# A change to a kernel

A Trainium2 kernel in Tile for eight cores. Each change is traced through the code before it is run; then its result is given, and at the end why.

## The inputs

From the reference program:

~~~python
D_MODEL = 1024
BATCH = 1
SEQ = 256
DEPTH = 1
NSA_HEADS = 8
NSA_KV_GROUPS = 2
NSA_HPG = NSA_HEADS // NSA_KV_GROUPS
NSA_HEAD_DIM = 64
NSA_WIDTH = NSA_HEADS * NSA_HEAD_DIM
NSA_KV_WIDTH = NSA_KV_GROUPS * NSA_HEAD_DIM
CMP_BLK = 32
CMP_STRIDE = 16
CMP_HID = 256
SEL_BLK = 64
N_SEL = 16
WINDOW = 512
Q_BLK = 128
ROPE_THETA = 10000.0
GDN_HEADS = 4
GDN_HEAD_DIM = 128
GDN_WIDTH = GDN_HEADS * GDN_HEAD_DIM
CONV_K = 4
GDN_CHUNK = 64
MIX_WIDTH = NSA_WIDTH + GDN_WIDTH
IN_SPLITS = (NSA_WIDTH, 6 * NSA_KV_WIDTH, 3 * NSA_HEADS, 3 * GDN_WIDTH, GDN_WIDTH, GDN_HEADS, GDN_HEADS)
IN_COLS = NSA_WIDTH + 6 * NSA_KV_WIDTH + 3 * NSA_HEADS + 4 * GDN_WIDTH + 2 * GDN_HEADS
PEER_HEADS = 8
PEER_TOPK = 16
N_KEYS = 128
N_EXPERTS = N_KEYS * N_KEYS
PEER_DKEY = 256
PEER_TBLK = 128
NEG_INF = -1e30
FORCE = 1e4
kernel_name = 'hybrid_nsa_gdn_peer'
_drawn_inputs = setup_float32
def setup_float32(seed: int = 0) -> dict:
    key = jax.random.key(0)
    ks = jax.random.split(key, 20)
    f32 = jnp.float32
    nrm = lambda k, shape, s: jax.random.normal(k, shape, f32) * s
    dt = jnp.exp(jax.random.uniform(ks[10], (DEPTH, GDN_HEADS), f32, math.log(1e-3), math.log(1e-1)))
    return {
        'x': nrm(ks[0], (BATCH, SEQ, D_MODEL), 1.0),
        'attn_norm': 1.0 + nrm(ks[1], (DEPTH, D_MODEL), 0.02),
        'w_in': nrm(ks[2], (DEPTH, D_MODEL, IN_COLS), D_MODEL ** -0.5),
        'nsa_q_gain': 1.0 + nrm(ks[3], (DEPTH, NSA_HEAD_DIM), 0.02),
        'nsa_k_gain': 1.0 + nrm(ks[4], (DEPTH, 3, NSA_HEAD_DIM), 0.02),
        'cmp_pos': nrm(ks[5], (DEPTH, 2, CMP_BLK, NSA_HEAD_DIM), 0.1),
        'cmp_w1': nrm(ks[6], (DEPTH, 2, CMP_BLK * NSA_HEAD_DIM, CMP_HID), (CMP_BLK * NSA_HEAD_DIM) ** -0.5),
        'cmp_w2': nrm(ks[7], (DEPTH, 2, CMP_HID, NSA_HEAD_DIM), CMP_HID ** -0.5),
        'gdn_conv': nrm(ks[8], (DEPTH, CONV_K, 3 * GDN_WIDTH), CONV_K ** -0.5),
        'gdn_a_log': jnp.log(jax.random.uniform(ks[9], (DEPTH, GDN_HEADS), f32, 1.0, 16.0)),
        'gdn_dt_bias': dt + jnp.log(-jnp.expm1(-dt)),
        'gdn_out_gain': 1.0 + nrm(ks[11], (DEPTH, GDN_HEAD_DIM), 0.02),
        'w_out': nrm(ks[12], (DEPTH, MIX_WIDTH, D_MODEL), MIX_WIDTH ** -0.5),
        'ffn_norm': 1.0 + nrm(ks[13], (DEPTH, D_MODEL), 0.02),
        'peer_w_query': nrm(ks[14], (DEPTH, D_MODEL, PEER_HEADS * PEER_DKEY), D_MODEL ** -0.5),
        'peer_subkeys': nrm(ks[15], (DEPTH, 2, N_KEYS, PEER_DKEY // 2), (PEER_DKEY // 2) ** -0.5),
        'peer_u': nrm(ks[16], (DEPTH, N_EXPERTS, D_MODEL), D_MODEL ** -0.5),
        'peer_v': nrm(ks[17], (DEPTH, N_EXPERTS, D_MODEL), 0.5),
    }
def setup_float32(seed=0):
    import zlib
    import numpy as np
    out = dict(_drawn_inputs(seed))
    spreads = {}
    factors = {'nsa_q_gain': 4.114, 'nsa_k_gain': 4.711}
    for name, (base, spread) in spreads.items():
        noise = np.random.default_rng([zlib.crc32(name.encode()), seed]).standard_normal(out[name].shape)
        drawn = base * np.exp(spread * noise) if base else spread * noise
        out[name] = jnp.asarray(drawn.astype(out[name].dtype))
    for name, factor in factors.items():
        out[name] = (out[name] * factor).astype(out[name].dtype)
    return out
def setup_inputs():
    return {k: jnp.asarray(v).astype(jnp.bfloat16) for k, v in setup_float32(0).items()}
~~~

## The kernel

This version passes the check below. Parts that the changes do not touch are left out, as marked.

~~~python
import contextlib
import math
import ml_dtypes
import numpy as np
import concourse.bass as bass
from concourse import mybir
F32 = mybir.dt.float32
BF = mybir.dt.bfloat16
F32R = mybir.dt.float32r
U16 = mybir.dt.uint16
ACT = mybir.ActivationFunctionType
ALU = mybir.AluOpType
# ... lines 13 to 22 left out
def _constants():
# ... lines 24 to 46 left out
    for tt in range(2):
        b["mc%d" % tt] = np.where((n[None] * 16 + 31 <= tt * 128 + p[:, None]) & (n[None] < 15), 0.0, NEG)
    b["bd16"] = (i // 16 == j // 16).astype(np.float32)
    for s in (32, 64, 128):
        b["lv%d" % s] = ((i // s == j // s) & (i // (s // 2) < j // (s // 2))).astype(np.float32)
    b["iota"] = np.broadcast_to(i, (128, 128)).astype(np.float32)
    def pack(d, dt):
        off, parts, at = {}, [], 0
        for k, v in d.items():
            off[k] = (at, at + v.shape[1])
            at += v.shape[1]
            parts.append(v.astype(np.float32))
# ... lines 59 to 64 stand in the diff
    out = outs[0]
    (foff, farr), (aoff, aarr), (boff, barr) = _constants()
    fdram, adram = nc.inline_tensor(farr, name="constf"), nc.inline_tensor(aarr, name="consta")
    bdram = nc.inline_tensor(barr, name="constb")
    mm = PE.matmul
    with tc.sbuf_pool(name="sb", bufs=1) as sb, tc.psum_pool(name="ps", bufs=1) as psp:
        tags = {"g8": 7, "ut": 4, "x0": 3, "x1": 3, "z0": 2, "z1": 2, "n15": 4, "oh": 2, "gx": 2, "ac": 2, "cf": 2, "pt": 2, "sh1": 1, "sh2": 2, "sh3": 1, "jx": 1}
# ... lines 72 to 76 left out
        def T(shape, dt, name, tag=None):
            pool = sb if name in keep or tag in ("g8", "ut") else phase[-1]
            if tag is None:
                return pool.tile(shape, dt, name=name)
            if tag == "t1":
                return pool.tile(shape, dt, name=name, bufs=2)
            return pool.tile(shape, dt, name=name, tag="tag_" + tag, bufs=tags[tag])
        def PS(tag, dt=F32):
            return psp.tile([128, 512 if dt == F32 else 1024], dt, name="b" + tag, tag=tag, bufs=banks[tag])
        def bc(col, n):
            return col.to_broadcast([128, n])
        def bmid(m, a):
            return m.rearrange("p (x b) -> p x b", x=1).to_broadcast([m.shape[0], a, m.shape[1]])
# ... lines 90 to 97 left out
        for tt in range(2):
            SY.dma_start(out=xt[:, tt, :], in_=xsrc[:, tt, :])
        ca = T(list(aarr.shape), BF, "ca")
        SC.dma_start(out=ca[:], in_=adram[:])
        gn = T([8, 2, 128], BF, "gn")
        SC.dma_start(out=gn[:, 0, :], in_=ins["attn_norm"][0].rearrange("(k p) -> k p", p=128))
# ... lines 104 to 106 left out
        def wl(dst, at, n):
            SY.dma_start(out=dst, in_=w_in[:, :, bass.ds(at, n)])
# ... lines 109 to 151 left out
        A = {k: ca[:, a:e] for k, (a, e) in aoff.items()}
        B = {k: cb[:, a:e] for k, (a, e) in boff.items()}
        Fc = {k: cf[:, a:e] for k, (a, e) in foff.items()}
        idb, onesb, idf = A["ident"], A["ones"], Fc["ident"]
# ... lines 156 to 165 left out
        def load_uv(lst, src, name, q):
            t = T([128, 4, 1024], BF, "%s%d" % (name, q), "g8")
            lst.append(t)
# ... lines 169 to 186 left out
        def more_v(e, q):
            if q == len(vload):
                vload.append(load_uv(v_nat, vsrc, "v", q))
# ... lines 190 to 193 left out
        GP.memset(eps[:], 1e-6)
        onec = T([128, 1], F32, "onec")
        GP.memset(onec[:], 1.0)
        mhalf = T([128, 2], F32, "mhalf")
        GP.memset(mhalf[:], -0.5)
        yy = T([128, 2, 128], BF, "yy")
        GP.memset(yy[:], 0.0)
        xc = T([128, 3, 260], F32R, "xc", "sh3")
        zf = T([128, 4], F32, "zf")
        GP.memset(zf[:], 0.0)
        for m in range(3):
            GP.tensor_copy(xc[:, m, 0:4], zf[:])
# ... lines 206 to 208 left out
        def weave(*gens):
            live = [[next(g), i, g] for i, g in enumerate(gens)]
            while live:
                live.sort(key=lambda e: e[:2])
                e = live[0]
                try:
                    e[0] = max(e[0], next(e[2]))
                except StopIteration:
                    live.pop(0)
# ... lines 218 to 231 left out
        def heat(count):
            pw = PS("n")
            for _ in range(2 * count):
                mm(pw[:, 0:256], lhsT=warm[:, 0:128], rhs=warm[:], start=True, stop=True)
        heat(5)
        for tt in range(2):
# ... lines 238 to 244 left out
            DVE.tensor_scalar(ss[:, tt : tt + 1], ss[:, tt : tt + 1], 1.0 / 1024, 1e-6, ALU.mult, ALU.add)
            GP.tensor_tensor(r[:, tt : tt + 1], ss[:, tt : tt + 1], mhalf[:, tt : tt + 1], ALU.pow)
        for k in range(4):
            SC.activation(xgh[:, k, :], xp(k), ACT.Copy, scale=ga32[:, k : k + 1])
            DVE.tensor_scalar(xgh[:, k + 4, :], xp(k + 4), ga32[:, k + 4 : k + 5], None, ALU.mult)
        for tt in range(2):
            DVE.tensor_scalar(dgh[:, tt, :], idb, r[:, tt : tt + 1], None, ALU.mult)
            DVE.scalar_tensor_tensor(dgl[:, tt, :], idb, r[:, tt : tt + 1], dgh[:, tt, :], ALU.mult, ALU.subtract)
        heat(2)
# ... lines 254 to 258 left out
        dgw = T([128, 12, 128], F32R, "dgw", "sh1")
        kq = T([128, 2, 256], BF, "kq")
        vT = T([128, 256], BF, "vT")
        def widen(m):
            (GP if m else DVE).tensor_tensor(dgw[:, m * 4 : m * 4 + 4, :], bmid(idb, 4), bin_(cw[:, m * 4 : m * 4 + 4], 128), ALU.mult)
        def conv4(m):
            p = PS("n" if m == 2 else "a")
            for j in range(4):
# ... lines 267 to 274 stand in the diff
        for m in range(3):
            PE.transpose(p[:, 4 * m : 4 * m + 4], cwn[:, m, :], idb[0:4, 0:4])
        DVE.tensor_copy(cols[:, 8:20], p[:, 0:12])
        for m in range(3):
            widen(m)
        pr = PS("g")
        for s, dg in enumerate((dgh, dgl)):
            mm(pr[:, 0:256], lhsT=onesb, rhs=dg[:].rearrange("p a b -> p (a b)"), start=s == 0, stop=s == 1)
        SC.activation(rbc[:], pr[:, 0:256], ACT.Copy)
# ... lines 284 to 294 left out
        yy_, last = {}, {}
# ... lines 296 to 299 left out
        ogf = T([128, 2], F32, "ogf")
        onr = T([128, 128], F32R, "onr")
        GP.tensor_copy(onr[:], onesb)
# ... lines 303 to 382 stand in the diff
                c_ = slice(c * 128, c * 128 + 128)
                pd = PS("a")
# ... lines 385 to 524 stand in the diff
            for k in range(8):
                PE.transpose(p3[:, k, :], u_nat[i // 4][:, i % 4, k * 128 : k * 128 + 128], idb)
            return i, p3
        def u_keep(turn, eng):
            i, p3 = turn
            o = uT[i // 4][:, :, (i % 4) * 128 : (i % 4) * 128 + 128]
            if eng is SC:
                SC.activation(o, p3, ACT.Copy)
# ... lines 533 to 557 left out
        def hidden(ph, jj, h, half):
            j_ = slice(jj * 64, jj * 64 + 64)
            for i in range(half * 16, half * 16 + 16):
                rhs = xin[j_, 0 : 2 - jj, half].rearrange("p s (n i) -> p i s n", i=16)[:, i % 16]
                out_ = ph[:, h * 32 : h * 32 + 32 - 16 * jj].rearrange("p (s n) -> p s n", n=16)
                mm(out_, lhsT=w1[half][j_, i % 16, h * 128 : h * 128 + 128], rhs=rhs, start=i == 0, stop=i == 31)
        def gelu(ph, jj):
            j_ = slice(2 * jj, 2 * jj + 2)
# ... lines 566 to 796 stand in the diff
        rep = T([128, 128, 16], BF, "rep")
        GP.tensor_copy(rep[:], bin_(B["iota"], 16))
        mixA = T([128, 8, 256], BF, "mixA")
        with tc.collective(replica_groups=GROUPS, shared_outs=[mixA[:]], sems=1) as cc:
            inc = cc.remote_dma_broadcast_einops(mixA[:], mixT[:], remote_sem=cc.sems[0], repeat="R p t -> S p R t")
# ... lines 802 to 816 left out
        io16 = B["iota"][:, 0:16]
# ... lines 818 to 830 left out
        def scores():
            yield 61.8
            px = [PS("a"), PS("a")]
            for tt in range(2):
# ... lines 835 to 838 left out
                SC.activation(pay[tt][:, 0:128], o, ACT.Copy, scale=gfs)
                DVE.scalar_tensor_tensor(pay[tt][:, 128:256], o, gfs, pay[tt][:, 0:128], ALU.mult, ALU.subtract)
# ... lines 841 to 847 left out
            with tc.collective(replica_groups=GROUPS, shared_outs=[x2A[0][:], x2A[1][:], sA[:]], sems=3) as cc:
                pat = "R p f -> S p R f"
# ... lines 850 to 864 left out
            SC.activation(resid[:].rearrange("p a b -> p (a b)"), p[:, 0:256], ACT.Copy)
# ... lines 866 to 872 left out
            def match(tt):
# ... lines 874 to 876 left out
                SC.activation(sS[tt][:].rearrange("p a b -> p (a b)"), p[:, 0:256], ACT.Copy)
# ... lines 878 to 882 left out
            SC.activation(qrs[0][:].rearrange("p a b -> p (a b)"), pqr[0][:, 0:256], ACT.Copy)
# ... lines 884 to 887 left out
            SC.activation(qrs[1][:].rearrange("p a b -> p (a b)"), pqr[1][:, 0:256], ACT.Copy)
            yield 71.9
            match(1)
        def norm():
            yield 67.0
            DVE.tensor_reduce(r2[:], sA[:].rearrange("p r t -> p t r"), AX.X, ALU.add)
            DVE.tensor_scalar(r2[:], r2[:], 1.0 / 1024, 1e-6, ALU.mult, ALU.add)
            GP.tensor_tensor(r2[:], r2[:], mhalf[:], ALU.pow)
            for q in range(1, 4):
                vload.append(load_uv(v_nat, vsrc, "v", q))
                for h in range(2):
                    GP.tensor_copy(v_nat[q][0:1, 2 * h, 0:1], r2[0:1, 0:1])
                    vload[q](SY, h)
            for tt in range(2):
                DVE.tensor_scalar(dg2[:, tt, :], idf, r2[:, tt : tt + 1], None, ALU.mult)
# ... lines 903 to 906 left out
            SC.activation(r2b[:].rearrange("p a b -> p (a b)"), pr2[:, 0:256], ACT.Copy)
# ... lines 908 to 961 left out
        def slots(tt):
# ... lines 963 to 967 left out
            with tc.collective(replica_groups=GROUPS, shared_outs=[sli[tt][:]], sems=1, stream="t%d" % tt) as cc:
                inc = cc.remote_dma_broadcast_einops(sli[tt][:], slo[:], remote_sem=cc.sems[0], rearrange="R k q (S c) -> S (R k) q c")
# ... lines 970 to 983 left out
        def exchange(tt):
            g = gin[tt]
            with tc.collective(replica_groups=GROUPS, shared_outs=[g[:]], sems=1, stream="t%d" % tt) as cc:
                inc = cc.remote_dma_broadcast_einops(
                    g[:].rearrange("p r i t -> p r (i t)"), gsd[tt][:].rearrange("p s i t -> p s (i t)"),
                    remote_sem=cc.sems[0], rearrange="R p S f -> S p R f")
# ... lines 990 to 1057 left out
        def scatter(tt):
# ... lines 1059 to 1061 left out
            with tc.collective(replica_groups=GROUPS, shared_outs=[prt[tt][:]], sems=1, stream="t%d" % tt) as cc:
                inc = cc.remote_dma_broadcast_einops(prt[tt][:], part[:], remote_sem=cc.sems[0], rearrange="R p S f -> S p R f")
                cc.wait_inc(cc.sems[0], inc, acquire=[prt[tt][:]])
        def total(tt):
# ... lines 1066 to 1069 left out
            with tc.collective(replica_groups=GROUPS, shared_outs=[res[tt][:]], sems=1, stream="t%d" % tt) as cc:
                inc = cc.remote_dma_broadcast_einops(res[tt][:], fin[tt][:], remote_sem=cc.sems[0], repeat="R p f -> S p R f")
# ... lines 1072 to 1089 left out
~~~

## The check

Each version is built for the chip and then run in the instruction-level simulator with its race detector on. The run must end, and the outputs must be finite and agree with the reference within bounds. A version can fail by a data race, a semaphore race, a deadlock, NaN or inf, wrong values, a read of memory that it has not written, or a refusal by the build. The simulator fills memory that was never written with NaN and refuses most reads of bytes that still belong to an earlier tile. Tile gives a tile its slot at its first write; tiles of one tag take their slots in the order in which the code first writes them, while other ready work may be reordered; a deadlock over slots is found when the kernel is built. The race detector takes semaphore waits and drains, with what follows from them, as order. Queue order serves between TensorE's matmuls and transposes, except in the row-tile case below; on another engine it does not order a compute instruction's write after an earlier compute instruction's read, whatever the distance. It also counts as data races, when nothing orders them, two engines on one PSUM bank and 32-partition quadrant, reads included; two matmuls from different row tiles of one tiling mode into one bank and quadrant; and two Pool instructions in which different Q7 cores both read or both write the same 16 partitions, the cores being counted from each operand's start partition. A wait on an engine's compute instruction covers its earlier compute instructions. Most reads of SBUF or PSUM bytes last written under another tensor's name are refused, padding included.

## Change 1, to the kernel above

~~~diff
--- before.py
+++ after.py
@@ -59,6 +59,7 @@
         return off, np.ascontiguousarray(np.concatenate(parts, 1).astype(dt))
     bf = ml_dtypes.bfloat16
     return pack(f, np.float32), pack(a, bf), pack(b, bf)
+PLAN = "llllllllllllllllllllllllllllllllllllllllllllllllllllllllllllllllllllllllllllllllllllllllllvvvvvvvvvvvvvvvvvvvvvvvvvvvvvvvvvvvvvvvvvvvvvvvvvvvvvvvvvvvvvvvvvvvvvvvvvvvvvvvvvvvvvvvvvvggggggggggggggggggggggggggggggggggggggggggggggggggggggggggggggggggggggggggggggggggggggggggssssssssssssssssssssssssssssssssssssssssssssssssssssssssssssssssssssssssssssssssssssssssss000000000000000000000000000000000000000000000000000000000000000000000000000000000000000000111111111111111111111111111111111111111111111111111111111111111111111111111111111111111111tttttttttttttttttttttttttttttttttttttttttttttttttttttttttttttttttttttttttttttttttttttttttteeeeeeeeeeeeeeeeeeeeeeeeeeeeeeeeeeeeeeeeeeeeeeeeeeeeeeeeeeeeeeeeeeeeeeeeeeeeeeeeeeeeeeeeeezzzzzzzzzzzzzzzzzzzzzzzzzzzzzzzzzzzzzzzzzzzzzzzzzzzzzzzzzzzzzzzzzzzzzzzzzzzzzzzzzzzzzzzzzzyyyyyyyyyyyyyyyyyyyyyyyyyyyyyyyyyyyyyyyyyyyyyyyyyyyyyyyyyyyyyyyyyyyyyyyyyyyyyyyyyyyyyyyyyyaaaaaaaaaaaaaaaaaaaaaaaaaaaaaaaaaaaaaaaaaaaaaaaaaaaaaaaaaaaaaaaaaaaaaaaaaaaaaaaaaaaaaaaaaappppppppppppppppppppppppppppppppppppppppppppppppppppppppppppppppppppppppppppppppppppppppppqqqqqqqqqqqqqqqqqqqqqqqqqqqqqqqqqqqqqqqqqqqqqqqqqqqqqqqqqqqqqqqqqqqqqqqqqqqqqqqqqqqqqqqqqqkkkkkkkkkkkkkkkkkkkkkkkkkkkkkkkkkkkkkkkkkkkkkkkkkkkkkkkkkkkkkkkkkkkkkkkkkkkkkkkkkkkkkkkkkkccccccccccccccccccccccccccccccccccccccccccccccccccccccccccccccccccccccccccccccccccccccccccmmmmmmmmmmmmmmmmmmmmmmmmmmmmmmmmmmmmmmmmmmmmmmmmmmmmmmmmmmmmmmmmmmmmmmmmmmmmmmmmmmmmmmmmmmuuuuuuuuuuuuuuuuuuuuuuuuuuuuuuuuuuuuuuuuuuuuuuuuuuuuuuuuuuuuuuuuuuuuuuuuuuuuuuuuuuuuuuuuuunnnnnnnnnnnnnnnnnnnnnnnnnnnnnnnnnnnnnnnnnnnnnnnnnnnnnnnnnnnnnnnnnnnnnnnnnnnnnnnnnnnnnnnnnn"
 def kernel(tc, ins, outs):
     nc = tc.nc
     PE, DVE, SC, GP, SY = nc.tensor, nc.vector, nc.scalar, nc.gpsimd, nc.sync
@@ -267,8 +268,9 @@
                 mm(p[:, 0:256], lhsT=dgw[:, m * 4 + j, :], rhs=xc[:, m, j : j + 256], start=j == 0, stop=j == 3)
             return p
         def lows():
+            yield
             for k in range(8):
-                yield (18.6, 19.0, 19.7, 20.3, 20.6, 23.1, 23.5, 24.3)[k]
+                yield
                 DVE.scalar_tensor_tensor(xgl[:, k, :], xp(k), ga32[:, k : k + 1], xgh[:, k, :], ALU.mult, ALU.subtract)
         chan_proj(0)
         p = PS("g", BF)
@@ -303,80 +305,111 @@
         def quad(ps):
             return ps[:].rearrange("p (a c b) -> p a c b", a=2, c=2)
         def values():
-            yield 20.5
+            yield
             chan.append(PS("n")[:, 0:256])
             chan_proj(2)
-            heat(2)
-            yield 21.5
+            yield
             DVE.tensor_tensor(xc[:, 2, 3:259], chan[2], rbc[:], ALU.mult)
-            yield 24.8
+            yield
             p = conv4(2)
+            yield
             sv = T([128, 384], F32, "sv", "n15")
             xv = T([128, 384], F32, "xv", "n15")
-            yield 25.2
+            yield
             DVE.tensor_scalar(sv[:, 0:256], p[:, 0:256], -85.0, None, ALU.max)
+            yield
             SC.activation(xv[:, 0:256], p[:, 0:256], ACT.Copy)
-            yield 27.0
+            yield
             SC.activation(sv[:, 0:256], sv[:, 0:256], ACT.Exp, scale=-1.0)
-            yield 27.7
+            yield
             SC.activation(sv[:, 0:256], sv[:, 0:256], ACT.Ln, bias=onec[:])
-            yield 28.25
+            yield
             SC.activation(sv[:, 0:256], sv[:, 0:256], ACT.Exp, scale=-1.0)
+            yield
             GP.tensor_tensor(vT[:], sv[:, 0:256], xv[:, 0:256], ALU.mult)
+            yield
+        gd = {}
+        IT = T([128, 2, 128], BF, "IT")
+        sc3 = T([128, 4], F32, "sc3")
+        Tu = [T([128, 128], BF, "Tu%d" % c) for c in range(2)]
         def gdn():
-            yield 18.5
+            yield
+            yield
             sqb = T([128, 2, 256], BF, "sqb")
             iur = T([128, 256], F32R, "iur")
             DVE.tensor_copy(iur[:], cf[:, 0:256])
+            yield
             idr, utr = iur[:, 0:128], iur[:, 128:256]
             ab = T([128, 2, 2], F32, "ab")
             hb32 = T([128, 2], F32, "hb32")
             DVE.tensor_copy(hb32[:], hb[:])
-            yield 19.1
+            yield
             DVE.tensor_tensor(sqb[:, 0], kq[:, 0], kq[:, 0], ALU.mult)
+            yield
             for tt in range(2):
                 DVE.tensor_scalar(tok[:, tt, 192:194], pab[:, tt * 2 : tt * 2 + 2], r[:, tt : tt + 1], None, ALU.mult)
+                yield
             DVE.tensor_scalar(ab[:, 0, :], tok[:, :, 192], hb32[:, 0:1], None, ALU.add)
+            yield
             DVE.tensor_scalar(ab[:, 1, :], tok[:, :, 193], -1.0, None, ALU.mult)
+            yield
             sp = T([128, 2, 2], F32, "sp")
             DVE.scalar_tensor_tensor(sp[:], ab[:], -1.0, ab[:], ALU.mult, ALU.min)
-            yield 19.5
+            yield
             DVE.tensor_tensor(sqb[:, 1], kq[:, 1], kq[:, 1], ALU.mult)
-            heat(1)
+            yield
             pkk = PS("a")
             pk = [pkk[:, 0:256], pkk[:, 256:512]]
             for c in range(2):
                 c_ = slice(c * 128, c * 128 + 128)
                 mm(pk[c].rearrange("p (a b) -> p a b", a=2), lhsT=kq[:, 0, c_], rhs=kq[:, :, c_], start=True, stop=True)
+                yield
             pst = PS("g")
             for a in range(2):
                 for c in range(2):
                     mm(pst[:, a * 2 + c : a * 2 + c + 1], lhsT=sqb[:, a, c * 128 : c * 128 + 128], rhs=onesb[:, 0:1], start=True, stop=True)
-            yield 20.8
+                    yield
+            yield
             ea = T([128, 1], F32, "ea")
             SC.activation(sp[:], sp[:], ACT.Exp)
+            yield
             SC.activation(sp[:], sp[:], ACT.Ln, bias=onec[:])
+            yield
             SC.activation(ea[:], hb32[:, 1:2], ACT.Exp)
+            yield
             lr = T([128, 4], F32, "lr")
             SC.activation(lr[:], pst[:, 0:4], ACT.Ln, bias=eps[:])
+            yield
             DVE.scalar_tensor_tensor(sp[:], ab[:], 0.0, sp[:], ALU.max, ALU.add)
+            yield
             vv = T([128, 4, 2], F32R, "vv")
             DVE.tensor_scalar(vv[:, 0, :], sp[:, 0, :], ea[:], -1.0, ALU.mult, ALU.mult)
+            yield
             lk = T([128, 2], F32, "lk")
             DVE.tensor_scalar(vv[:, 2, :], lr[:, 0:2], 0.5, None, ALU.mult)
+            yield
             DVE.tensor_scalar(lk[:], lr[:, 0:2], -0.5, None, ALU.mult)
+            yield
             DVE.tensor_scalar(vv[:, 3, :], lr[:, 2:4], -0.5, math.log(128**-0.5), ALU.mult, ALU.add)
+            yield
             bL = T([128, 2], F32, "bL")
             DVE.scalar_tensor_tensor(vv[:, 1, :], sp[:, 1, :], -1.0, lk[:], ALU.mult, ALU.add)
+            yield
             DVE.scalar_tensor_tensor(bL[:], sp[:, 1, :], -1.0, lk[:], ALU.mult, ALU.add)
+            yield
             pgc = PS("g")
             mm(pgc[:, 0:2], lhsT=utr, rhs=vv[:, 0, :], start=True, stop=True)
+            yield
             mm(pgc[:, 2:4], lhsT=onr[:], rhs=vv[:, 0, :], start=True, stop=True)
+            yield
             gc = T([128, 4], F32, "gc")
             DVE.tensor_copy(gc[:], pgc[:, 0:4])
+            yield
             bU = T([128, 2], F32, "bU")
             DVE.tensor_tensor(bU[:], lk[:], gc[:, 0:2], ALU.subtract)
+            yield
             DVE.tensor_tensor(bL[:], bL[:], gc[:, 0:2], ALU.add)
+            yield
             Dm = T([128, 2, 3, 128], F32, "Dm")
             eg = T([128, 128], F32, "eg")
             for c in range(2):
@@ -385,140 +418,183 @@
                 nq = 3 + c
                 pd4 = pd[:, 0 : nq * 128].rearrange("p (q n) -> p q n", q=nq)
                 mm(pd4, lhsT=bc(vv[:, 0, c : c + 1], 128), rhs=bmid(utr, nq), start=True, stop=False)
+                yield
                 mm(pd4, lhsT=idb, rhs=cb[:, 0 : nq * 128].rearrange("p (q n) -> p q n", q=nq), start=False, stop=False)
+                yield
                 for q, kind in enumerate((1, 2, 3, 3)[:nq]):
                     mm(pd4[:, q], lhsT=bc(vv[:, kind, c : c + 1], 128), rhs=idr, start=False, stop=q == nq - 1)
+                    yield
                 SC.activation(Dm[:, c, 0, :], pd4[:, 0], ACT.Exp, bias=bU[:, c : c + 1])
+                yield
                 SC.activation(Dm[:, c, 1, :], pd4[:, 1], ACT.Exp, bias=bL[:, c : c + 1], scale=-1.0)
+                yield
                 SC.activation(Dm[:, c, 2, :], pd4[:, 2], ACT.Exp, bias=bU[:, c : c + 1])
+                yield
                 if c:
                     SC.activation(eg[:], pd4[:, 3], ACT.Exp)
-                yield 21.9 + 0.6 * c
-            IT = T([128, 2, 128], BF, "IT")
-            Ad, X, Al = [], [], []
-            for c in range(2):
-                yield 23.8 + 1.0 * c
-                AU = T([128, 2, 128], F32R, "AU%d" % c)
-                DVE.tensor_tensor(AU[:], bmid(pk[c][:, 0:128], 2), Dm[:, c, 0:2, :], ALU.mult)
-                ad = T([128, 2, 128], F32R, "Ad%d" % c)
-                DVE.tensor_tensor(ad[:], AU[:], bmid(B["bd16"], 2), ALU.mult)
-                x = T([128, 2, 2, 128], F32R, "X%d" % c, "x%d" % c)
-                al = {}
-                for s in (32, 64, 128):
-                    al[s] = T([128, 128], F32R, "Al%d_%d" % (s, c))
-                    GP.tensor_tensor(al[s][:], AU[:, 1], B["lv%d" % s], ALU.mult)
-                Ad.append(ad)
-                X.append(x)
-                Al.append(al)
+                    yield
+                yield
+            gd.update(bU=bU, bL=bL, gc=gc, sp=sp, Dm=Dm, pk=pk, eg=eg, sqb=sqb)
+        def inverse(c):
+            yield
+            pk, Dm = gd["pk"], gd["Dm"]
+            AU = T([128, 2, 128], F32R, "AU%d" % c)
+            DVE.tensor_tensor(AU[:], bmid(pk[c][:, 0:128], 2), Dm[:, c, 0:2, :], ALU.mult)
+            yield
+            Ad = T([128, 2, 128], F32R, "Ad%d" % c)
+            DVE.tensor_tensor(Ad[:], AU[:], bmid(B["bd16"], 2), ALU.mult)
+            yield
+            x = T([128, 2, 2, 128], F32R, "X%d" % c, "x%d" % c)
+            al = {}
+            for s in (32, 64, 128):
+                al[s] = T([128, 128], F32R, "Al%d_%d" % (s, c))
+                GP.tensor_tensor(al[s][:], AU[:, 1], B["lv%d" % s], ALU.mult)
+                yield
+            q4 = quad(PS("a"))
+            for a in range(2):
+                mm(q4[:, a, 0], lhsT=Ad[:, 1 - a], rhs=Ad[:, a], start=True, stop=True)
+                yield
+            SC.activation(x[:, :, 0, :], q4[:, :, 0], ACT.Copy)
+            yield
+            DVE.tensor_tensor(x[:, :, 1, :], bmid(idf, 2), Ad[:], ALU.subtract)
+            yield
+            DVE.tensor_tensor(IT[:, c, :], pk[c][:, 128:256], Dm[:, c, 2, :], ALU.mult)
+            yield
+            for lvl in range(3):
                 q4 = quad(PS("a"))
+                y = T([128, 2, 2, 128], F32R, "X%d" % c, "x%d" % c)
                 for a in range(2):
-                    mm(q4[:, a, 0], lhsT=Ad[c][:, 1 - a], rhs=Ad[c][:, a], start=True, stop=True)
-                SC.activation(X[c][:, :, 0, :], q4[:, :, 0], ACT.Copy)
-                DVE.tensor_tensor(x[:, :, 1, :], bmid(idf, 2), ad[:], ALU.subtract)
-                DVE.tensor_tensor(IT[:, c, :], pk[c][:, 128:256], Dm[:, c, 2, :], ALU.mult)
-            for lvl in range(3):
-                for c in range(2):
-                    yield 25.4 + 0.9 * lvl + 0.6 * c
-                    x = X[c]
-                    q4 = quad(PS("a"))
+                    if lvl < 2:
+                        mm(q4[:, a], lhsT=x[:, 1 - a, 0], rhs=x[:, a], start=True, stop=True)
+                        yield
+                    else:
+                        mm(q4[:, a, 1], lhsT=x[:, 1 - a, 0], rhs=x[:, a, 1], start=True, stop=True)
+                        yield
+                if lvl < 2:
+                    SC.activation(y[:, :, 0, :], q4[:, :, 0], ACT.Copy)
+                    yield
+                DVE.tensor_tensor(y[:, :, 1, :], x[:, :, 1, :], q4[:, :, 1], ALU.add)
+                yield
+                x = y
+            R = x[:, :, 1, :]
+            for s in (32, 64, 128):
+                pz = PS("a")
+                Z = T([128, 128], F32R, "Z%d" % c, "z%d" % c)
+                mm(pz[:, 0:128], lhsT=al[s][:], rhs=R[:, 0], start=True, stop=True)
+                yield
+                SC.activation(Z[:], pz[:, 0:128], ACT.Copy)
+                yield
+                pr = quad(PS("a"))
+                mm(pr[:, 0, 0], lhsT=R[:, 1], rhs=Z[:], start=True, stop=True)
+                yield
+                if s < 128:
+                    mm(pr[:, 1, 0], lhsT=Z[:], rhs=R[:, 1], start=True, stop=True)
+                    yield
                     y = T([128, 2, 2, 128], F32R, "X%d" % c, "x%d" % c)
-                    for a in range(2):
-                        if lvl < 2:
-                            mm(q4[:, a], lhsT=x[:, 1 - a, 0], rhs=x[:, a], start=True, stop=True)
-                        else:
-                            mm(q4[:, a, 1], lhsT=x[:, 1 - a, 0], rhs=x[:, a, 1], start=True, stop=True)
-                    if lvl < 2:
-                        SC.activation(y[:, :, 0, :], q4[:, :, 0], ACT.Copy)
-                    DVE.tensor_tensor(y[:, :, 1, :], x[:, :, 1, :], q4[:, :, 1], ALU.add)
-                    X[c] = y
-            sc3 = T([128, 4], F32, "sc3")
+                    DVE.tensor_tensor(y[:, :, 1, :], R, pr[:, :, 0], ALU.subtract)
+                    yield
+                    R = y[:, :, 1, :]
+                else:
+                    DVE.tensor_tensor(Tu[c][:], R[:, 0], pr[:, 0, 0], ALU.subtract)
+                    yield
+        def scales():
+            yield
+            bU, bL, gc, sp, eg = (gd[k] for k in ("bU", "bL", "gc", "sp", "eg"))
             DVE.tensor_tensor(sc3[:, 0:1], gc[:, 2:3], bU[:, 0:1], ALU.add)
+            yield
             DVE.tensor_copy(sc3[:, 1:2], bL[:, 1:2])
+            yield
             DVE.tensor_scalar(sc3[:, 2:4], sp[:, 1, :], -1.0, None, ALU.mult)
+            yield
             SC.activation(sc3[:], sc3[:], ACT.Exp)
-            R = [X[c][:, :, 1, :] for c in range(2)]
-            Tu = [T([128, 128], BF, "Tu%d" % c) for c in range(2)]
-            yy_["sc3"] = sc3
+            yield
             GP.tensor_tensor(qd1[:], kq[:, 1, 128:256], eg[:], ALU.mult)
-            for li, s in enumerate((32, 64, 128)):
-                for c in range(2):
-                    yield 28.0 + 1.1 * li + 0.5 * c
-                    pz = PS("a")
-                    Z = T([128, 128], F32R, "Z%d" % c, "z%d" % c)
-                    mm(pz[:, 0:128], lhsT=Al[c][s][:], rhs=R[c][:, 0], start=True, stop=True)
-                    SC.activation(Z[:], pz[:, 0:128], ACT.Copy)
-                    yield 28.4 + 1.1 * li + 0.5 * c
-                    pr = quad(PS("a"))
-                    mm(pr[:, 0, 0], lhsT=R[c][:, 1], rhs=Z[:], start=True, stop=True)
-                    if s < 128:
-                        mm(pr[:, 1, 0], lhsT=Z[:], rhs=R[c][:, 1], start=True, stop=True)
-                        y = T([128, 2, 2, 128], F32R, "X%d" % c, "x%d" % c)
-                        DVE.tensor_tensor(y[:, :, 1, :], R[c], pr[:, :, 0], ALU.subtract)
-                        R[c] = y[:, :, 1, :]
-                    else:
-                        DVE.tensor_tensor(Tu[c][:], R[c][:, 0], pr[:, 0, 0], ALU.subtract)
+            yield
+        def gdn_end():
+            yield
+            sqb = gd["sqb"]
             vn = T([128, 2, 128], BF, "vn")
             S1 = T([128, 128], BF, "S1")
             w1T = T([128, 128], BF, "w1T")
-            yield 31.5
+            yield
             pv0 = PS("a")
             mm(pv0[:, 0:128], lhsT=Tu[0][:], rhs=vb[:, 0, :], start=True, stop=True)
+            yield
             DVE.tensor_copy(vn[:, 0, :], pv0[:, 0:128])
+            yield
             pw1 = PS("a")
             mm(pw1[:, 0:128], lhsT=kb1[:], rhs=Tu[1][:], start=True, stop=True)
+            yield
             SC.activation(w1T[:], pw1[:, 0:128], ACT.Copy, scale=-1.0)
-            yield 32.2
+            yield
             pw2 = PS("a")
             mm(pw2[:, 0:128], lhsT=kd0[:], rhs=vn[:, 0, :], start=True, stop=True)
+            yield
             DVE.tensor_copy(S1[:], pw2[:, 0:128])
-            yield 32.8
+            yield
             pu1 = PS("a")
             mm(pu1[:, 0:128], lhsT=Tu[1][:], rhs=vb[:, 1, :], start=True, stop=False)
+            yield
             mm(pu1[:, 0:128], lhsT=w1T[:], rhs=S1[:], start=False, stop=True)
+            yield
             DVE.tensor_copy(vn[:, 1, :], pu1[:, 0:128])
-            yield 33.4
+            yield
             po = PS("a")
             po2 = [po[:, 0:128], po[:, 128:256]]
             mm(po2[0][:, 0:128], lhsT=IT[:, 0, :], rhs=vn[:, 0, :], start=True, stop=True)
+            yield
             mm(po2[1][:, 0:128], lhsT=qd1[:], rhs=S1[:], start=True, stop=False)
+            yield
             mm(po2[1][:, 0:128], lhsT=IT[:, 1, :], rhs=vn[:, 1, :], start=False, stop=True)
+            yield
             os_ = T([128, 2], F32, "os_")
             for c in range(2):
                 SC.activation(sqb[:, 0, c * 128 : c * 128 + 128], po2[c], ACT.Square, accum_out=os_[:, c : c + 1])
-            yield 34.2
+                yield
+            yield
             DVE.tensor_scalar(os_[:], os_[:], 1.0 / 128, 1e-6, ALU.mult, ALU.add)
+            yield
             GP.tensor_tensor(os_[:], os_[:], mhalf[:], ALU.pow)
+            yield
             yy_["po2"], yy_["os"] = po2, os_
         kd0 = T([128, 128], BF, "kd0")
         kb1 = T([128, 128], BF, "kb1")
         vb = T([128, 2, 128], BF, "vb")
         qd1 = T([128, 128], BF, "qd1")
         def turned():
-            yield 28.7
-            sc3 = yy_["sc3"]
+            yield
+            yield
             pt = PS("g", BF)
             for c in range(2):
                 c_ = slice(c * 128, c * 128 + 128)
                 PE.transpose(pt[:, c_], kq[:, 0, c_], idb)
+                yield
                 PE.transpose(pt[:, 256 + c * 128 : 384 + c * 128], vT[:, c_], idb)
+                yield
             for at, e, dst, a, s in ((29.05, DVE, vb[:, 0, :], 256, 2), (29.55, SC, kb1[:], 128, 1), (30.15, SC, kd0[:], 0, 0), (30.65, DVE, vb[:, 1, :], 384, 3)):
-                yield at
+                yield
                 if e is SC:
                     SC.activation(dst, pt[:, a : a + 128], ACT.Copy, scale=sc3[:, s : s + 1])
+                    yield
                 else:
                     DVE.tensor_scalar(dst, pt[:, a : a + 128], sc3[:, s : s + 1], None, ALU.mult)
+                    yield
         def gdn_tail():
-            yield 35.8
+            yield
             po2, os_ = yy_["po2"], yy_["os"]
             for c in range(2):
                 DVE.scalar_tensor_tensor(yy[:, c, 64:128], po2[c][:, 0:64], os_[:, c : c + 1], gz[:, c, :], ALU.mult, ALU.mult)
+                yield
             DVE.tensor_copy(ogf[64:128, 0:1], ogb[64:128, :])
+            yield
             DVE.tensor_copy(ogf[:, 1:2], gfb[:])
-            yield 36.4
+            yield
             py = PS("a", BF)
             for c in range(2):
                 PE.transpose(py[:, c * 128 : c * 128 + 128], yy[:, c, :], idb)
+                yield
             SC.activation(mixT[64:128, :], py[64:128, 0:256], ACT.Copy, scale=ogf[64:128, 0:1])
+            yield
         def u_turn(i, tag="u"):
             p = PS(tag, BF)
             p3 = p[:].rearrange("p (k e) -> p k e", k=8)
@@ -566,231 +642,308 @@
             ph3 = ph[:, 0:64].rearrange("p (h n) -> p h n", h=2)
             if jj == 0:
                 SC.activation(hs[:], ph3, ACT.Copy)
+                yield
                 for h in range(2):
                     DVE.scalar_tensor_tensor(hx[:, h, :], hs[:, h, 16:31], hs[:, h, 15:16], hs[:, h, 0:15], ALU.add, ALU.add)
+                    yield
             else:
                 for h in range(2):
                     DVE.tensor_scalar(hx[:, 2 + h, :], ph3[:, h, 0:15], ph3[:, h, 15:16], None, ALU.add)
+                    yield
             DVE.tensor_tensor(h2_[:, j_], hx[:, j_], hx[:, j_], ALU.mult)
+            yield
             DVE.tensor_scalar(h2_[:, j_], h2_[:, j_], 0.044715 * c2, c2, ALU.mult, ALU.add)
+            yield
             DVE.tensor_tensor(h3_[:, j_], h2_[:, j_], hx[:, j_], ALU.mult)
+            yield
             SC.activation(h3_[:, j_], h3_[:, j_], ACT.Exp, scale=-1.0)
+            yield
         def gelu2(jj):
             j_ = slice(2 * jj, 2 * jj + 2)
             DVE.tensor_scalar(h3_[:, j_], h3_[:, j_], 1.0, None, ALU.add)
+            yield
             DVE.reciprocal(h3_[:, j_], h3_[:, j_])
+            yield
             DVE.tensor_tensor(hg[:, j_], hx[:, j_], h3_[:, j_], ALU.mult)
+            yield
         def second(jj):
             pc = PS("u")
             for h in range(2):
                 mm(pc[0:15, 0:64], lhsT=hg[:, jj * 2 + h, :], rhs=w2f[:, jj, h, :], start=h == 0, stop=h == 1)
             return pc
         def compress_k():
-            yield 23.7
+            yield
             GP.memset(xin[:, 1, :, 240:256], 0.0)
+            yield
             pkc = PS("u")
             for s, xx in enumerate((xgh, xgl)):
                 for k in range(8):
                     if k % 4 == 0:
-                        yield 23.8 + 1.1 * s + 0.11 * k
+                        yield
                     mm(pkc[:, 0:256], lhsT=Wc[:, k, 0:128], rhs=xx[:, k, :], start=(s == 0 and k == 0), stop=(s == 1 and k == 7))
-            yield 25.9
+            yield
             kcv = T([128, 256], F32, "kcv")
             DVE.tensor_tensor(kcv[:], pkc[:, 0:256], rbc[:], ALU.mult)
-            yield 26.6
+            yield
             for h in range(2):
                 SC.activation(xin[:, 0, h, 0:240], kcv[:, h * 16 : h * 16 + 240], ACT.Copy)
+                yield
                 GP.tensor_tensor(xin[0:64, 1, h, 0:240], kcv[0:64, h * 16 : h * 16 + 240], xin[0:64, 0, h, 0:240], ALU.subtract)
-            yield 26.8
+                yield
+            yield
             p = PS("u", BF)
             PE.transpose(p[:, 0:32], cpos[:].rearrange("i j d -> i (j d)"), idb[0:32, 0:32])
+            yield
             DVE.tensor_copy(xin[:, 0, :, 240:256], p[:, 0:32].rearrange("p (h i) -> p h i", h=2))
+            yield
             GP.tensor_copy(w2f[:], w2b[:])
+            yield
             GP.tensor_tensor(cg[:, 0, :], Fc["ccos"][0:16, :], kcg[0:16, :], ALU.mult)
+            yield
             GP.tensor_tensor(cg[:, 1, :], Fc["csin"][0:16, :], kcg[0:16, :], ALU.mult)
+            yield
             ph = PS("u")
             for g in range(4):
-                yield 28.2 + 0.5 * g
+                yield
                 hidden(ph, 0, g // 2, g % 2)
-            yield 30.4
-            gelu(ph, 0)
-            yield 31.2
-            gelu2(0)
-            yield 31.9
+                yield
+            yield
+            yield from gelu(ph, 0)
+            yield
+            yield from gelu2(0)
+            yield
             pc = second(0)
-            yield 32.4
+            yield
             SC.activation(kcs[0:15, :], pc[0:15, 0:64], ACT.Square, accum_out=kss[0:15, :])
+            yield
             for a in range(2):
                 DVE.tensor_tensor(kcy[0:15, a, :], pc[0:15, 0:64], cg[0:15, a, :], ALU.mult)
+                yield
             SC.activation(kss[0:15, :], kss[0:15, :], ACT.Ln, scale=1.0 / 64, bias=eps[0:15, :])
+            yield
             SC.activation(kss[0:15, :], kss[0:15, :], ACT.Exp, scale=-0.5)
+            yield
             DVE.tensor_tensor(kcr[0:15, 0:32], kcy[0:15, 0, 0:32], kcy[0:15, 1, 32:64], ALU.subtract)
+            yield
             DVE.tensor_tensor(kcr[0:15, 32:64], kcy[0:15, 0, 32:64], kcy[0:15, 1, 0:32], ALU.add)
+            yield
             DVE.tensor_scalar(dk[0:15, 0:15], idf[0:15, 0:15], kss[0:15, :], None, ALU.mult)
-            yield 33.3
+            yield
             p = PS("g")
             mm(p[0:64, 0:15], lhsT=kcr[0:15, :], rhs=dk[0:15, 0:15], start=True, stop=True)
+            yield
             DVE.tensor_copy(kcT[:, 0:15], p[0:64, 0:15])
-            yield 35.15
+            yield
             pcs = PS("u")
             pc3 = pcs[:, 0:32].rearrange("p (t n) -> p t n", t=2)
             for tt in range(2):
                 mm(pc3[:, tt, 0:15], lhsT=qT[:, tt * 128 : tt * 128 + 128], rhs=kcT[:, 0:15], start=True, stop=False)
+                yield
                 mm(pc3[:, tt, 0:15], lhsT=idb, rhs=B["mc%d" % tt][:, 0:15], start=False, stop=True)
-            yield 35.7
+                yield
+            yield
             DVE.tensor_reduce(nm[:, :, 2], pc3[:, :, 0:15], AX.X, ALU.max, negate=True)
+            yield
             for tt in range(2):
                 last["c"] = SC.activation(Pc[:, tt, 0:15], pc3[:, tt, 0:15], ACT.Exp, bias=nm[:, tt, 2:3], accum_out=zs[:, tt, 2:3])
-            yield 36.9
+                yield
+            yield
             DVE.reciprocal(ft[:, :, 2], zs[:, :, 2])
+            yield
             DVE.tensor_tensor(ft[:, :, 2], ft[:, :, 2], gate[:, :, 0], ALU.mult)
+            yield
             DVE.tensor_tensor(ft[:, :, 2], ft[:, :, 2], Fc["anyc"], ALU.mult)
+            yield
             for tt in range(2):
                 DVE.tensor_scalar(Pcb[:, tt, 0:15], Pc[:, tt, 0:15], ft[:, tt, 2:3], None, ALU.mult)
-            yield 37.3
+                yield
+            yield
             pct = PS("u", BF)
             for tt in range(2):
                 PE.transpose(pct[0:15, tt * 128 : tt * 128 + 128], Pcb[:, tt, 0:15], idb)
-            yield 37.7
+                yield
+            yield
             DVE.tensor_copy(pcT[0:15].rearrange("p a b -> p (a b)"), pct[0:15, 0:256])
+            yield
         def compress_v():
-            yield 31.3
+            yield
             ph = PS("u")
             for g in range(4):
-                yield 31.3 + 0.45 * g
+                yield
                 hidden(ph, 1, g // 2, g % 2)
-            yield 33.6
-            gelu(ph, 1)
-            yield 34.4
-            gelu2(1)
-            yield 35.3
+                yield
+            yield
+            yield from gelu(ph, 1)
+            yield
+            yield from gelu2(1)
+            yield
             pc = second(1)
-            yield 36.2
+            yield
             SC.activation(vc[0:15, :], pc[0:15, 0:64], ACT.Copy)
+            yield
         cosg = T([128, 2, 3, 64], F32, "cosg")
         sing = T([128, 2, 3, 64], F32, "sing")
         vsw = T([128, 2, 2, 64], BF, "vsw")
         def gates():
-            yield 29.5
+            yield
+            yield
             pz = PS("u")
             for tt in range(2):
                 for k in range(8):
                     if k % 4 == 0:
-                        yield 29.6 + 0.8 * tt + 0.1 * k
+                        yield
                     mm(pz[:, tt * 195 : tt * 195 + 195], lhsT=xgh[:, k, tt * 128 : tt * 128 + 128], rhs=Wt[:, k, 194:389], start=k == 0, stop=k == 7)
-            yield 31.1
+            yield
             SC.activation(tok[:, 0, 194:389], pz[:, 0:195], ACT.Copy, scale=r[:, 0:1])
+            yield
             DVE.tensor_scalar(tok[:, 1, 194:389], pz[:, 195:390], r[:, 1:2], None, ALU.mult)
-            yield 31.6
+            yield
             SC.activation(sg[:], tok[:, :, 194:261], ACT.Exp, scale=-1.0)
+            yield
             DVE.tensor_scalar(sg[:], sg[:], 1e37, None, ALU.min)
-            yield 32.2
+            yield
             SC.activation(sg[:], sg[:], ACT.Ln, bias=onec[:])
+            yield
             SC.activation(sg[:], sg[:], ACT.Exp, scale=-1.0)
+            yield
             GP.tensor_tensor(gz[:], sg[:, :, 3:67], tok[:, :, 197:261], ALU.mult)
+            yield
             GP.tensor_copy(vsw[:].rearrange("p t a d -> p t (a d)"), tok[:, :, 261:389])
+            yield
         def attend():
+            yield
             GP.tensor_scalar(qkg[:, 0, :], qkg[:, 0, :], 0.125, None, ALU.mult)
+            yield
             for tt in range(2):
                 for nm_, dst in (("cos", cosg), ("sin", sing)):
                     GP.tensor_tensor(dst[:, tt], bmid(Fc[nm_][:, tt * 64 : tt * 64 + 64], 3), qkg[:], ALU.mult)
+                    yield
             ptok = [PS("n"), PS("n")]
             for tt in range(2):
                 t_ = slice(tt * 128, tt * 128 + 128)
                 for s in range(2):
                     for k in range(8):
                         if k % 4 == 0:
-                            yield 26.1 + 1.8 * tt + 0.9 * s + 0.11 * k
+                            yield
                         mm(ptok[tt][:, 0:192], lhsT=(xgh, xgl)[s][:, k, t_], rhs=Wt[:, k, 0:192], start=(k == 0 and s == 0), stop=(k == 7 and s == 1))
             ms = T([128, 2, 3], F32, "ms")
             sqt = T([128, 2, 192], F32, "sqt", "n15")
-            yield 28.0
+            yield
             SC.activation(tok[:, 0, 0:192], ptok[0][:, 0:192], ACT.Copy, scale=r[:, 0:1])
+            yield
             SC.activation(sqt[:, 0], tok[:, 0, 0:192], ACT.Square)
-            yield 29.8
+            yield
             DVE.tensor_scalar(tok[:, 1, 0:192], ptok[1][:, 0:192], r[:, 1:2], None, ALU.mult)
+            yield
             SC.activation(sqt[:, 1], tok[:, 1, 0:192], ACT.Square)
+            yield
             DVE.tensor_reduce(ms[:], sqt[:].rearrange("p t (a d) -> p t a d", a=3), AX.X, ALU.add)
-            yield 30.5
+            yield
             SC.activation(ms[:], ms[:], ACT.Ln, scale=1.0 / 64, bias=eps[:])
+            yield
             SC.activation(ms[:], ms[:], ACT.Exp, scale=-0.5)
+            yield
             yc = T([128, 2, 3, 64], F32, "yc", "n15")
             ys = T([128, 2, 3, 64], F32, "ys", "n15")
             rp = T([128, 2, 3, 64], F32, "rp", "n15")
             half = lambda t, h: t[:].rearrange("p t a (h d) -> p (t a) h d", h=2)[:, :, h, :]
             t384 = lambda t: t[:].rearrange("p t a d -> p t (a d)")
-            yield 30.3
+            yield
             DVE.tensor_tensor(t384(ys), tok[:, :, 0:192], t384(sing), ALU.mult)
-            yield 30.8
+            yield
             DVE.tensor_tensor(t384(yc), tok[:, :, 0:192], t384(cosg), ALU.mult)
-            yield 31.3
+            yield
             DVE.tensor_tensor(half(rp, 0), half(yc, 0), half(ys, 1), ALU.subtract)
+            yield
             DVE.tensor_tensor(half(rp, 1), half(yc, 1), half(ys, 0), ALU.add)
-            yield 32.0
+            yield
             DVE.tensor_tensor(rp[:].rearrange("p t a d -> p (t a) d"), rp[:].rearrange("p t a d -> p (t a) d"), bin_(ms[:].rearrange("p t a -> p (t a)"), 64), ALU.mult)
+            yield
             kT = T([64, 2, 256], F32, "kT", "sh3")
             pq, pkk = PS("n"), PS("n")
             pkk3 = pkk[:].rearrange("p (a t) -> p a t", a=2)
-            yield 32.5
+            yield
             for tt in range(2):
                 t_ = slice(tt * 128, tt * 128 + 128)
                 PE.transpose(pq[0:64, t_], rp[:, tt, 0, :], idf)
+                yield
                 for a in range(2):
                     PE.transpose(pkk3[0:64, a, t_], rp[:, tt, 1 + a, :], idf)
+                    yield
             SC.activation(qT[:], pq[0:64, 0:256], ACT.Copy)
+            yield
             DVE.tensor_copy(kT[:], pkk3[0:64])
-            Pf = T([128, 2, 2, 256], F32, "Pf", "sh1")
-            Pb = T([128, 2, 2, 256], BF, "Pb")
-            pT = T([128, 6, 128], BF, "pT")
-            yield 33.5
-            sps = [PS("n"), PS("n")]
-            for tt in (1, 0):
+            yield
+            at_.update(kT=kT, Pf=T([128, 2, 2, 256], F32, "Pf", "sh1"), Pb=T([128, 2, 2, 256], BF, "Pb"))
+        at_ = {}
+        pT = T([128, 6, 128], BF, "pT")
+        def soft(tt):
+                yield
+                kT, Pf, Pb = (at_[k] for k in ("kT", "Pf", "Pb"))
+                ps_ = PS("n")
                 L = 128 * (tt + 1)
                 t_ = slice(tt * 128, tt * 128 + 128)
-                s3 = sps[tt][:, 0 : 2 * L].rearrange("p (a l) -> p a l", a=2)
+                s3 = ps_[:, 0 : 2 * L].rearrange("p (a l) -> p a l", a=2)
                 mm(s3, lhsT=qT[:, t_], rhs=kT[:, :, 0:L], start=True, stop=False)
+                yield
                 mm(s3[:, :, tt * 128 : L], lhsT=idb, rhs=bmid(B["mcau"], 2), start=False, stop=True)
-                yield 35.6 - 0.7 * tt
+                yield
                 DVE.tensor_reduce(nm[:, tt, 0:2], s3, AX.X, ALU.max, negate=True)
+                yield
                 for a in range(2):
                     last["s"] = SC.activation(Pf[:, tt, a, 0:L], s3[:, a, :], ACT.Exp, bias=nm[:, tt, a : a + 1], accum_out=zs[:, tt, a : a + 1])
-            pnt = PS("n", BF)
-            for tt in (1, 0):
-                L = 128 * (tt + 1)
-                yield 36.9 - 0.8 * tt
+                    yield
                 DVE.reciprocal(ft[:, tt, 0:2], zs[:, tt, 0:2])
+                yield
                 DVE.tensor_tensor(ft[:, tt, 0:2], ft[:, tt, 0:2], gate[:, tt, 1:3], ALU.mult)
+                yield
                 for a in range(2):
                     DVE.tensor_scalar(Pb[:, tt, a, 0:L], Pf[:, tt, a, 0:L], ft[:, tt, a : a + 1], None, ALU.mult)
+                    yield
+                pnt = PS("n", BF)
                 for a in range(2):
                     for b in range(tt + 1):
-                        ix = 2 * tt + a * (tt + 1) + b
+                        ix = a * (tt + 1) + b
                         PE.transpose(pnt[:, ix * 128 : ix * 128 + 128], Pb[:, tt, a, b * 128 : b * 128 + 128], idb)
-            yield 37.6
-            SC.activation(pT[:].rearrange("p a b -> p (a b)"), pnt[:, 0:768], ACT.Copy)
+                        yield
+                SC.activation(pT[:, 2 * tt : 4 * tt + 2].rearrange("p a b -> p (a b)"), pnt[:, 0 : 256 * tt + 256], ACT.Copy)
+                yield
+        def mixes():
+            yield
             SC.preload_act_table_set("gelu_apprx_tanh_and_others")
-            yield 38.2
+            yield
             pov = PS("n")
             for tt in range(2):
                 o = pov[0:64, tt * 128 : tt * 128 + 128]
                 mm(o, lhsT=vc[0:15, :], rhs=pcT[0:15, tt, :], start=True, stop=False)
+                yield
                 for a in range(2):
                     for b in range(tt + 1):
                         mm(o, lhsT=vsw[:, b, a, :], rhs=pT[:, 2 * tt + a * (tt + 1) + b, :], start=False, stop=(a == 1 and b == tt))
-            yield 39.0
+                        yield
+            yield
             DVE.tensor_copy(mixT[0:64, :], pov[0:64, 0:256])
+            yield
         skT = T([128, 2, 128], F32, "skT")
         def turns():
+            yield
             for i, (t, e, tag) in enumerate(((33.35, SC, "u"), (39.1, DVE, "u"), (39.2, SC, "u"), (39.3, DVE, "n"), (39.4, DVE, "n"))):
-                yield t
+                yield
                 u_keep(u_turn(i, tag), e)
         def keys_turned():
-            yield 36.0
+            yield
             p = PS("g", BF)
             for hf in range(2):
                 PE.transpose(p[:, hf * 128 : hf * 128 + 128], skn[:, hf, :], idb)
+                yield
             SC.activation(skT[:].rearrange("p a b -> p (a b)"), p[:, 0:256], ACT.Copy)
-        weave(lows(), values(), gdn(), compress_k(), compress_v(), gates(), attend(), turned(), gdn_tail(), turns(), keys_turned())
+            yield
+        parts = {
+            "l": lows(), "v": values(), "g": gdn(), "0": inverse(0), "1": inverse(1), "s": scales(), "t": turned(), "e": gdn_end(), "y": gdn_tail(),
+            "k": compress_k(), "c": compress_v(), "z": gates(), "a": attend(), "p": soft(0), "q": soft(1), "m": mixes(), "u": turns(), "n": keys_turned(),
+        }
+        for c in PLAN:
+            next(parts[c], None)
         pools[0].__exit__(None, None, None)
         pools.append(tc.sbuf_pool(name="pd", bufs=1, reuse_waits="tile"))
         phase.append(pools[1].__enter__())
~~~

### Trace

**Step 1. Inventory, in the diff's order.**
- `PLAN` is a new string: long runs of one letter each, in the order l v g s 0 1 t e z y a p q k c m u n.
- `lows` gets bare yields; `xgl` is written as before.
- `values`: bare yields and `heat(2)` removed. Tags n (PSUM) and n15.
- `gdn` is split into `gdn`, `inverse(c)`, `scales` and `gdn_end`. `IT`, `sc3`, `Tu` move outside, results pass through `gd`, and `heat(1)` goes. PSUM tags a and g; SBUF tags x0/x1, z0/z1.
- `turned` and `gdn_tail`: bare yields, with `sc3` taken from the closure.
- `gelu` and `gelu2` become generators; `compress_k` and `compress_v` use `yield from`. Tags u and g.
- `attend` is split into `attend`, `soft(tt)` and `mixes`. `pT` moves outside, `kT`, `Pf`, `Pb` pass through `at_`, and `pnt` becomes one tile per `tt`.
- `weave(...)` is replaced by `for c in PLAN: next(parts[c], None)`.

**Step 2. Does every generator finish within its run of letters?**
Each run is about 90 letters. `compress_k` is the longest generator. It has 13 yields through the `xin` loop and its closing yield, 18 after `cg`, 26 after the four `hidden` groups, and 34 after `gelu` (1 + 2 + 4). It reaches 39 before `second`, 48 after `dk`, 56 after the `pcs` loop, 60 after the exps, 71 after `pcT` and 72 in all.

`gdn` counts 34 through the second `bL`, then 9 for c=0 and 11 for c=1, making 54. `attend` has 43, and one `inverse` about 40. All fit. A finished generator is harmless because `next` has the default `None`.

**Step 3. Is any Python name missing when read?**
- `gd.update(...)` is reached after `gdn`'s 54th yield, inside the g run; s, 0, 1 and e follow.
- `at_ = {}` is executed before the loop, and `attend` fills it before p and q.
- `qd1`, `kb1`, `kd0`, `vb` are closure names bound before the loop starts.
- `yy_["po2"], yy_["os"]` are set in e and read in y.
- `yy_["sc3"]` lost its writer; its only printed reader, `turned`, now uses `sc3` itself.

**Step 4. Is any tile read in program order before it is written?**
- `turned` reads `vT` (v) and `sc3` (s).
- `gdn_end` reads `Tu[0]`, `Tu[1]` and `IT` (0 and 1), `vb`, `kb1`, `kd0` (t), and `qd1` (s, from `eg`, which `gdn` writes at `if c:`).
- `gdn_tail` reads `gz`, written by z just before y.
- `soft` reads `gate`, whose definition is left out; the gate sigmoid `sg` is finished in z, ahead of p.
- `compress_k` reads `xgl` (l), `qT` (a) and `gate`.
- `mixes` reads `vc` (c), `pcT` (k), `pT` (p, q) and `vsw` (z).

No consumer precedes its producer.

**Step 5. PSUM tag a: can `pkk` starve the inversions?**
`pkk` is live from `gdn` until `inverse(1)` writes `IT[:, 1]`. Beside it stands one `pd`, then one `q4`, then one of `pz` or `pr`: `Z` consumes `pz` before `PS("a")` is called for `pr`, and the subtraction consumes `pr` before the next `pz`. The peak is two. The unchanged `px = [PS("a"), PS("a")]` needs two as well, so at least two exist. `po` lives from e to y; z takes only tag u, and `py` comes after the last read of `po2`. This tag cannot deadlock.

**Step 6. PSUM tags n, g, u.**
`attend` holds two `ptok`, both read before `pq` and the inner `pkk` are written. `soft` holds `ps_`, whose last reader is the exp loop, and only then `pnt`. The peak is two, the number that the unchanged `ptok` pair already requires.

One suspicion is `pab`, whose tag is left out. It is now read after all of `values`. If it sat on n, it would stand beside `chan[2]`, which the `xc` multiply releases before `conv4(2)` takes its tile, so the peak would again be two. On g or u, `values` never competes.

Tag g is sequential: `pst` is read by `lr` before `pgc`, `pt` is drained within t, and `p` in k and n follow. Tag u holds one tile at a time in z, k and c. `turns` evacuates each tile with `u_keep` before the next.

**Step 7. Shared SBUF tags.**
- n15 has four slots. `sv` and `xv` end in v; then `sqt`, `yc`, `ys`, `rp` use four.
- sh1 has one slot. `dgw` is last read by `conv4(2)` in v, and `Pf` is first written in p.
- sh3 has one slot. `xc` ends in v; `kT` is first written in a.
- x0 and x1 have three slots each. `x` and `y` are at most two live; z0 and z1 never exceed two.

In these tags, each tile that reuses a slot is first written after the last read of the tile it replaces. No new tile size appears, so no sum is needed.

**Step 8. Indices of the divided `pT`.**
For tt=0, `ix = a`, two transposes fill columns 0–255, and the copy goes to `pT[:, 0:2]`, 256 columns. For tt=1, `ix = 2a + b`, four transposes fill 0–511, and the copy goes to `pT[:, 2:6]`, 512 columns. `mixes` reads `2*tt + a*(tt+1) + b`: 0, 1, then 2 to 5. The counts match and all six blocks are written. `Pf` and `Pb` for tt=0 are written and read only in 0:128.

**Step 9. Accumulation groups and bank sharing.**
The Trainium skill's PSUM page says that a second `first_mm` in a bank and 32-partition quadrant clears the bits of a group still open there. Groups in `pz` (gates), `pcs`, `pov`, `ph` and `po` still open and close one after another. In `po`, `po2[0]` is a single closed matmul ahead of the `po2[1]` pair. `pd4` starts once over the whole region and then accumulates. In `ps_` the full-width start precedes the masked add. The new yields add no matmul between these, because each generator runs alone.

Two engines reading one tile (`pz`, `pt`, `s3`, `po2`) touch one PSUM tensor, on which Tile serializes different engines.

**Step 10. Removed instructions and Pool neighbours.**
The `heat` calls wrote PSUM tiles that nothing reads; with them go only warmth and slot turns. No wait was written by hand in the changed region. Pool operations changed neighbours, but every printed Pool operand there starts at partition 0, so the same core serves the same 16 partitions each time. Operand types and engines are unchanged.

**Step 11. Weighing.**
The change reorders emission and divides generators at data boundaries. The riskiest new access is `soft`, reading `kT` through `at_` and writing `Pf` into `dgw`'s slot; `conv4(2)` finishing in the v run closes it. The next is `pkk` held across both inversions, closed by one other tag-a tile live at a time. The hidden `banks`, `pab` and `gate` lines leave a small residue. The forecast is a pass.

Verdict before the run: it passes the check (chance of passing: 88 in 100).

### Result

The version passed the check.

## Why change 1 passed

A near version read memory that it had not written, or went out of bounds:

~~~text
concourse.bass_interp.WorkerFailure: Worker process crashed during simulation: 1 (exit code 1), 2 (exit code 1), 3 (exit code 1), 4 (exit code 1), 5 (exit code 1), 6 (exit code 1), 7 (exit code 1), 8 (exit code 1)
Worker 1 raised RuntimeError: Attempt to read data for sbuf tensor xin_373 (id: 89) accessed memory that's potentially conflicting with
- junk_214 (line 84, id: 47)
(The other workers' errors are in this exception's `raised`, and on stderr.)
~~~

From that version to this one:

~~~diff
--- before.py
+++ after.py
@@ -60,5 +60,5 @@
     bf = ml_dtypes.bfloat16
     return pack(f, np.float32), pack(a, bf), pack(b, bf)
-PLAN = "llllllllllllllllllllllllllllllllllllllllllllllllllllllllllllllllllllllllllllllllllllllllllvvvvvvvvvvvvvvvvvvvvvvvvvvvvvvvvvvvvvvvvvvvvvvvvvvvvvvvvvvvvvvvvvvvvvvvvvvvvvvvvvvvvvvvvvvggggggggggggggggggggggggggggggggggggggggggggggggggggggggggggggggggggggggggggggggggggggggggssssssssssssssssssssssssssssssssssssssssssssssssssssssssssssssssssssssssssssssssssssssssss000000000000000000000000000000000000000000000000000000000000000000000000000000000000000000111111111111111111111111111111111111111111111111111111111111111111111111111111111111111111tttttttttttttttttttttttttttttttttttttttttttttttttttttttttttttttttttttttttttttttttttttttttteeeeeeeeeeeeeeeeeeeeeeeeeeeeeeeeeeeeeeeeeeeeeeeeeeeeeeeeeeeeeeeeeeeeeeeeeeeeeeeeeeeeeeeeeezzzzzzzzzzzzzzzzzzzzzzzzzzzzzzzzzzzzzzzzzzzzzzzzzzzzzzzzzzzzzzzzzzzzzzzzzzzzzzzzzzzzzzzzzzyyyyyyyyyyyyyyyyyyyyyyyyyyyyyyyyyyyyyyyyyyyyyyyyyyyyyyyyyyyyyyyyyyyyyyyyyyyyyyyyyyyyyyyyyyaaaaaaaaaaaaaaaaaaaaaaaaaaaaaaaaaaaaaaaaaaaaaaaaaaaaaaaaaaaaaaaaaaaaaaaaaaaaaaaaaaaaaaaaaappppppppppppppppppppppppppppppppppppppppppppppppppppppppppppppppppppppppppppppppppppppppppqqqqqqqqqqqqqqqqqqqqqqqqqqqqqqqqqqqqqqqqqqqqqqqqqqqqqqqqqqqqqqqqqqqqqqqqqqqqqqqqqqqqqqqqqqcccccccccccccccccccccccccccccccccccccccccccccccccccccccccccccccccccccccccccccccccccccccccckkkkkkkkkkkkkkkkkkkkkkkkkkkkkkkkkkkkkkkkkkkkkkkkkkkkkkkkkkkkkkkkkkkkkkkkkkkkkkkkkkkkkkkkkkmmmmmmmmmmmmmmmmmmmmmmmmmmmmmmmmmmmmmmmmmmmmmmmmmmmmmmmmmmmmmmmmmmmmmmmmmmmmmmmmmmmmmmmmmmuuuuuuuuuuuuuuuuuuuuuuuuuuuuuuuuuuuuuuuuuuuuuuuuuuuuuuuuuuuuuuuuuuuuuuuuuuuuuuuuuuuuuuuuuunnnnnnnnnnnnnnnnnnnnnnnnnnnnnnnnnnnnnnnnnnnnnnnnnnnnnnnnnnnnnnnnnnnnnnnnnnnnnnnnnnnnnnnnnn"
+PLAN = "llllllllllllllllllllllllllllllllllllllllllllllllllllllllllllllllllllllllllllllllllllllllllvvvvvvvvvvvvvvvvvvvvvvvvvvvvvvvvvvvvvvvvvvvvvvvvvvvvvvvvvvvvvvvvvvvvvvvvvvvvvvvvvvvvvvvvvvggggggggggggggggggggggggggggggggggggggggggggggggggggggggggggggggggggggggggggggggggggggggggssssssssssssssssssssssssssssssssssssssssssssssssssssssssssssssssssssssssssssssssssssssssss000000000000000000000000000000000000000000000000000000000000000000000000000000000000000000111111111111111111111111111111111111111111111111111111111111111111111111111111111111111111tttttttttttttttttttttttttttttttttttttttttttttttttttttttttttttttttttttttttttttttttttttttttteeeeeeeeeeeeeeeeeeeeeeeeeeeeeeeeeeeeeeeeeeeeeeeeeeeeeeeeeeeeeeeeeeeeeeeeeeeeeeeeeeeeeeeeeezzzzzzzzzzzzzzzzzzzzzzzzzzzzzzzzzzzzzzzzzzzzzzzzzzzzzzzzzzzzzzzzzzzzzzzzzzzzzzzzzzzzzzzzzzyyyyyyyyyyyyyyyyyyyyyyyyyyyyyyyyyyyyyyyyyyyyyyyyyyyyyyyyyyyyyyyyyyyyyyyyyyyyyyyyyyyyyyyyyyaaaaaaaaaaaaaaaaaaaaaaaaaaaaaaaaaaaaaaaaaaaaaaaaaaaaaaaaaaaaaaaaaaaaaaaaaaaaaaaaaaaaaaaaaappppppppppppppppppppppppppppppppppppppppppppppppppppppppppppppppppppppppppppppppppppppppppqqqqqqqqqqqqqqqqqqqqqqqqqqqqqqqqqqqqqqqqqqqqqqqqqqqqqqqqqqqqqqqqqqqqqqqqqqqqqqqqqqqqqqqqqqkkkkkkkkkkkkkkkkkkkkkkkkkkkkkkkkkkkkkkkkkkkkkkkkkkkkkkkkkkkkkkkkkkkkkkkkkkkkkkkkkkkkkkkkkkccccccccccccccccccccccccccccccccccccccccccccccccccccccccccccccccccccccccccccccccccccccccccmmmmmmmmmmmmmmmmmmmmmmmmmmmmmmmmmmmmmmmmmmmmmmmmmmmmmmmmmmmmmmmmmmmmmmmmmmmmmmmmmmmmmmmmmmuuuuuuuuuuuuuuuuuuuuuuuuuuuuuuuuuuuuuuuuuuuuuuuuuuuuuuuuuuuuuuuuuuuuuuuuuuuuuuuuuuuuuuuuuunnnnnnnnnnnnnnnnnnnnnnnnnnnnnnnnnnnnnnnnnnnnnnnnnnnnnnnnnnnnnnnnnnnnnnnnnnnnnnnnnnnnnnnnnn"
 def kernel(tc, ins, outs):
     nc = tc.nc
~~~

The tightest point is `xin`. `compress_v` calls `hidden(ph, 1, ...)`, whose matmuls read `xin[j_, 0 : 2 - jj, half]`, that is `xin[64:128, 0:1]`. In the printed code only `compress_k` writes those bytes: `SC.activation(xin[:, 0, h, 0:240], ...)` and the `DVE.tensor_copy` into `xin[:, 0, :, 240:256]`. It also writes `w2f`, which `second(1)` reads.

Tile takes dependencies from the order in which the code emits instructions, and the loop `for c in PLAN: next(parts[c], None)` sets that order. `PLAN` here puts the k run before the c run, so all of `compress_k` is emitted first.

The near version differs only in `PLAN`, with c before k. Its `hidden(ph, 1, ...)` was emitted before any write to `xin`. The message fits: a read of `xin_373` met bytes that conflict with `junk_214`. It names no instruction, but in the printed code the matmul in `hidden` with `jj` = 1 is the only read of `xin` that this order puts before its writes.

The rule is the check's: most reads of bytes still belonging to an earlier tile are refused, and this matmul's is one of them. In the kernel before the change, the `weave` keys protected this: `compress_k` wrote `xin` at 26.6 and 26.8, and `compress_v` started at 31.3.

On a chip. No chip run of this version is shown, and a pass in the simulator leaves that open.

The trace in hindsight. Step 4 decided it: "No consumer precedes its producer" is true here, but its list omits `compress_v` reading `xin` and `w2f` from `compress_k`, the one order that the near version broke.

Step 2 miscounts. "56 after the pcs loop" is 55 with its closing yield; "60 after the exps" is 59; "71 after pcT" and "72 in all" are both 69. "`attend` has 43" is 37. All still fit a run of about 90, so the conclusion stands.

Steps 4 and 6 rested on the left-out `gate`, `pab` and `banks` lines; the pass settles those doubts for this build.

To carry over. When interleaved generators are re-emitted in a new order under Tile, list every read in one generator of bytes that another writes for it, and check that the writer's run comes first in the order string.
